# A change to a kernel

A Trainium2 kernel in Tile. Each change is traced through the code before it is run; then its result is given, and at the end why.

## The inputs

From the reference program:

~~~python
D_MODEL = 2048
BATCH = 1
SEQ = 256
DEPTH = 1
D_SSM = 1024
SSM_GROUP = 16
N_SSM_GROUPS = D_SSM // SSM_GROUP
SSM_STATE = 64
DT_MIN = 1e-3
DT_MAX = 1e-1
N_HEADS = 8
HEAD_DIM = 128
D_ATT = N_HEADS * HEAD_DIM
Q_BLOCK = 128
N_BRANCHES = 2
D_IN_PROJ = D_SSM + 3 * D_ATT + N_BRANCHES * D_MODEL
N_EXPERT_GROUPS = 4
EXPERTS_PER_GROUP = 8
N_EXPERTS = N_EXPERT_GROUPS * EXPERTS_PER_GROUP
TOP_K_IN_GROUP = 2
D_FF_EXPERT = 512
EPS = 1e-6
kernel_name = "hybrid_s5_stickbreaking_hmoe_block"
~~~

The reference program's inputs, by name, type and shape:

~~~text
x: float32 [1, 256, 2048]
attn_norm_g: float32 [1, 2048]
w_in: float32 [1, 2048, 8192]
lambda_re: float32 [1, 64, 64]
lambda_im: float32 [1, 64, 64]
log_dt: float32 [1, 64]
ssm_b_re: float32 [1, 64, 64, 16]
ssm_b_im: float32 [1, 64, 64, 16]
ssm_c_re: float32 [1, 64, 16, 64]
ssm_c_im: float32 [1, 64, 16, 64]
ssm_d: float32 [1, 1024]
w_glu: float32 [1, 1024, 1024]
q_norm_g: float32 [1, 128]
k_norm_g: float32 [1, 128]
w_branch_ssm: float32 [1, 1024, 2048]
w_branch_att: float32 [1, 1024, 2048]
w_out: float32 [1, 2048, 2048]
ffn_norm_g: float32 [1, 2048]
router_group_w: float32 [1, 2048, 4]
router_group_b: float32 [1, 4]
router_expert_w: float32 [1, 2048, 32]
router_expert_b: float32 [1, 32]
expert_w_gate: float32 [1, 32, 2048, 512]
expert_w_up: float32 [1, 32, 2048, 512]
expert_w_down: float32 [1, 32, 512, 2048]
~~~

## The kernel

This version passes the check below.

~~~python
import math
from contextlib import ExitStack
import concourse.bass as bass
import concourse.tile as tile
from concourse import mybir
from concourse._compat import with_exitstack
from concourse.masks import make_identity
F32 = mybir.dt.float32
F32R = mybir.dt.float32r
I32 = mybir.dt.int32
AF = mybir.ActivationFunctionType
OP = mybir.AluOpType
AX = mybir.AxisListType
PSUM = bass.MemoryType.PSUM
P = 128
T = 256
D = 2048
EPS = 1e-6
NE = 32
CAP = 32
BIG = 1.0e4
NEG = -1.0e30
MAGIC = 12582912.0
@with_exitstack
def hybrid_block(ctx, tc, A, out):
    nc = tc.nc
    vec, act, pe, sp, pool = nc.vector, nc.scalar, nc.tensor, nc.sync, nc.gpsimd
    U = [ctx.enter_context(tc.tile_pool(name=f"u{i}", bufs=1)) for i in range(10)]
    def unit(i, shape, dt, name):
        return U[i].tile(shape, dt, name=name, tag="u")
    def slot(h, shape, dt, name):
        return U[6].tile(shape, dt, name=name, tag=f"h{h}")
    cp = ctx.enter_context(tc.tile_pool(name="cp", bufs=1))
    wctx = ExitStack()
    wp = wctx.enter_context(tc.tile_pool(name="wp", bufs=3))
    pacc = ctx.enter_context(tc.tile_pool(name="pacc", bufs=4, space=PSUM))
    pbg = ctx.enter_context(tc.tile_pool(name="pbg", bufs=2, space=PSUM))
    ctx.enter_context(tc.manual_schedule())
    def acc_tile(name="acc"):
        return pacc.tile([P, 512], F32, name=name, tag="acc")
    def bg_tile(k):
        return pbg.tile([P, 512], F32, name="bg" + "ab"[k], tag="bg" + "ab"[k])
    blocks = []
    def add_block(src, nk, begin, mm, fin):
        blocks.append((src, nk, begin, mm, fin))
    subs = []
    raw_t, hl_t = {}, {}
    def dma(i):
        if i >= len(subs):
            return
        src, s = subs[i][:2]
        raw_t[i] = wp.tile([P, 2, 512], F32, name="raw", tag="raw")
        sp.dma_start(raw_t[i], src[:, 2 * s:2 * s + 2, :])
    def split(i):
        if i >= len(subs):
            return
        raw = raw_t.pop(i)
        h = wp.tile([P, 2, 512], F32R, name="wh", tag="wh")
        l = wp.tile([P, 2, 512], F32R, name="wl", tag="wl")
        act.copy(h, raw)
        vec.tensor_tensor(l, raw, h, op=OP.subtract)
        hl_t[i] = (h, l)
    xh = unit(0, [P, 16, T], F32R, "xh")
    xl = unit(1, [P, 16, T], F32R, "xl")
    xT = unit(4, [P, 16, T], F32, "xT")
    g1 = cp.tile([P, 16], F32, name="g1")
    small = cp.tile([P, 3, 32], F32, name="lamdt")
    dsk = cp.tile([P, 8], F32, name="dsk")
    qkg = cp.tile([P, 2], F32, name="qkg")
    g2 = cp.tile([P, 16], F32, name="g2")
    wrg = cp.tile([P, 16, 36], F32, name="wrg")
    rbias = cp.tile([P, 36], F32, name="rbias")
    ident = cp.tile([P, P], F32, name="ident")
    make_identity(nc, ident)
    ones = cp.tile([P, P], F32, name="ones")
    pool.memset(ones, 1.0)
    uge = cp.tile([P, P], F32, name="uge")
    pool.affine_select(out=uge, in_=ones, pattern=[[-1, P]], compare_op=OP.is_ge, fill=0.0,
                       base=0, channel_multiplier=1)
    ult = cp.tile([P, P], F32, name="ult")
    pool.affine_select(out=ult, in_=ones, pattern=[[1, P]], compare_op=OP.is_gt, fill=0.0,
                       base=0, channel_multiplier=-1)
    nmask = cp.tile([P, P], F32, name="nmask")
    pool.memset(nmask, 0.0)
    pool.affine_select(out=nmask, in_=nmask, pattern=[[1, P]], compare_op=OP.is_gt, fill=NEG,
                       base=0, channel_multiplier=-1)
    iota = cp.tile([P, 32], F32, name="iota")
    pool.iota(iota, pattern=[[1, 32]], base=0, channel_multiplier=0, allow_small_or_imprecise_dtypes=True)
    iotan = cp.tile([P, 32], F32, name="iotan")
    vec.tensor_scalar(iotan, iota, -BIG, None, op0=OP.add)
    desc = cp.tile([P, 8], F32, name="desc")
    vec.tensor_scalar(desc, iota[:, 0:8], -1.0, 8.0, op0=OP.mult, op1=OP.add)
    def rsqrt(y, v, t):
        act.activation(t, v, AF.Sqrt)
        vec.reciprocal(y, t)
        vec.tensor_tensor(t, y, y, op=OP.mult)
        vec.tensor_tensor(t, t, v, op=OP.mult)
        vec.tensor_scalar(t, t, -0.5, 1.5, op0=OP.mult, op1=OP.add)
        vec.tensor_tensor(y, y, t, op=OP.mult)
    rstd = cp.tile([P, 2], F32, name="rstd")
    rstdB = cp.tile([P, T], F32, name="rstdB")
    uy = unit(2, [P, 2, 8, T], F32, "uy")
    uT, yT = uy[:, 0], uy[:, 1]
    prog = {"step": 0}
    def b_orient(src, nk, lh, ll, fin, flag=None):
        st = {}
        def begin():
            if flag:
                need(flag)
            st["a"] = [acc_tile() for _ in range(2)]
        def mm(s, h, l):
            for kk in range(2):
                k = 2 * s + kk
                for t in range(2):
                    a = st["a"][t]
                    tt = slice(t * P, t * P + P)
                    pe.matmul(a, lh(k)[:, tt], h[:, kk], start=(k == 0), stop=False)
                    pe.matmul(a, lh(k)[:, tt], l[:, kk], start=False, stop=False)
                    pe.matmul(a, ll(k)[:, tt], h[:, kk], start=False, stop=(k == nk - 1))
        add_block(src, nk, begin, mm, lambda: fin(st["a"]))
    def a_orient(src, nk, rh, rl, fin, banks, flag=None):
        st = {}
        def begin():
            if flag:
                need(flag)
            st["a"] = banks()
        def mm(s, h, l):
            for kk in range(2):
                k = 2 * s + kk
                for m in range(4):
                    a = st["a"][m][:, 0:T]
                    mc = slice(m * P, m * P + P)
                    pe.matmul(a, h[:, kk, mc], rh(k), start=(k == 0), stop=False)
                    pe.matmul(a, h[:, kk, mc], rl(k), start=False, stop=False)
                    pe.matmul(a, l[:, kk, mc], rh(k), start=False, stop=(k == nk - 1))
        add_block(src, nk, begin, mm, lambda: fin(st["a"]))
    acc4 = lambda: [acc_tile() for _ in range(4)]
    bg4 = lambda: [bg_tile(0), bg_tile(0), bg_tile(1), bg_tile(1)]
    def u_fin(n):
        def f(a):
            for m in range(4):
                vec.tensor_tensor(uT[:, 4 * n + m, :], a[m][:, 0:T], rstdB, op=OP.mult)
            if n == 1:
                prog["u"] = True
        return f
    for n in range(2):
        a_orient(A["win"][n], 16, lambda k: xh[:, k], lambda k: xl[:, k], u_fin(n), bg4 if n == 0 else acc4)
    S = {}
    def qkv_fin(which, half):
        def f(a):
            if which == 0 and half == 0:
                S["vq"] = unit(9, [P, 4, 1024], F32, "vq")
                S["qk"] = unit(3, [P, 2, 2, 1024], F32, "qk")
            if which == 2 and half == 0:
                S["v"] = S["vq"][:, 0:2]
            for t in range(2):
                dst = (S["v"][:, t] if which == 2 else S["qk"][:, which, t])[:, 512 * half:512 * half + 512]
                act.activation(dst, a[t], AF.Copy, scale=rstd[:, t:t + 1])
            prog[("qkv", which, half)] = True
        return f
    for which in range(3):
        for half in range(2):
            b_orient(A["win"][2 + 2 * which + half], 16, lambda k: xh[:, k], lambda k: xl[:, k], qkv_fin(which, half))
    def gate_fin(which, n):
        def f(a):
            if n == 0:
                need("qkT" if which == 1 else "att")
                S["gate", which] = unit(3 if which == 1 else 4, [P, 2, D], F32, f"gate{which}")
            for t in range(2):
                act.activation(S["gate", which][:, t, 512 * n:512 * n + 512], a[t], AF.Sigmoid,
                               scale=rstd[:, t:t + 1])
        return f
    for n in range(4):
        b_orient(A["win"][12 + n], 16, lambda k: xh[:, k], lambda k: xl[:, k], gate_fin(1, n))
    YA = {}
    def att_fin(n):
        def f(a):
            c = slice(512 * n, 512 * n + 512)
            for t in range(2):
                g = S["gate", 1][:, t, c]
                vec.tensor_tensor(g, a[t], g, op=OP.mult)
        return f
    for n in range(4):
        b_orient(A["wba"][n], 8, lambda k: YA[k][0], lambda k: YA[k][1], att_fin(n), "att")
    for n in range(4):
        b_orient(A["win"][8 + n], 16, lambda k: xh[:, k], lambda k: xl[:, k], gate_fin(0, n))
    def glu_fin(n):
        def f(a):
            if n == 0:
                ys = unit(7, [P, 2, 8, T], F32R, "ys")
                S["ys"] = (ys[:, 0], ys[:, 1])
            for m in range(4):
                b = 4 * n + m
                act.activation(uT[:, b], a[m][:, 0:T], AF.Sigmoid)
                vec.tensor_tensor(uT[:, b], uT[:, b], yT[:, b], op=OP.mult)
                act.copy(S["ys"][0][:, b], uT[:, b])
                vec.tensor_tensor(S["ys"][1][:, b], uT[:, b], S["ys"][0][:, b], op=OP.subtract)
        return f
    for n in range(2):
        a_orient(A["wglu"][n], 8, lambda k: S["z"][0][:, k], lambda k: S["z"][1][:, k], glu_fin(n), acc4, "z")
    def ssm_fin(n):
        def f(a):
            c = slice(512 * n, 512 * n + 512)
            if n == 0:
                S["mh"] = unit(0, [P, 16, T], F32R, "mh")
                S["ml"] = unit(1, [P, 16, T], F32R, "ml")
            for t in range(2):
                g = S["gate", 0][:, t, c]
                m = S["gate", 1][:, t, c]
                vec.tensor_tensor(g, a[t], g, op=OP.mult)
                vec.tensor_tensor(m, m, g, op=OP.add)
            for t in range(2):
                later(1, lambda t=t: merge_tr(n, t))
        return f
    def merge_tr(n, t):
        ps = bg_tile(t)
        for i in range(4):
            k = 4 * n + i
            pe.transpose(ps[:, P * i:P * i + P], S["gate", 1][:, t, P * k:P * k + P], ident)
        tt = slice(P * t, P * t + P)
        pv = ps.rearrange("p (i c) -> p i c", i=4)
        act.copy(S["mh"][:, 4 * n:4 * n + 4, tt], pv)
        vec.tensor_tensor(S["ml"][:, 4 * n:4 * n + 4, tt], pv, S["mh"][:, 4 * n:4 * n + 4, tt], op=OP.subtract)
    for n in range(4):
        b_orient(A["wbs"][n], 8, lambda k: S["ys"][0][:, k], lambda k: S["ys"][1][:, k], ssm_fin(n))
    ssq = cp.tile([P, 2, 4], F32, name="ssq")
    def out_fin(n):
        def f(a):
            c = slice(512 * n, 512 * n + 512)
            x2 = S["x2"]
            if n == 0:
                xt2 = unit(2, [P, 4, 4, T], F32, "xt2")
                S["xt2"] = [xt2[:, i] for i in range(4)]
                S["lg"] = [bg_tile(1), bg_tile(1)]
            for t in range(2):
                vec.tensor_tensor(x2[:, t, c], x2[:, t, c], a[t], op=OP.add)
            for t in range(2):
                later(1, lambda t=t: x2_tr(n, t))
            for t in range(2):
                later(2, lambda t=t: route_mm(n, t))
        return f
    def x2_tr(n, t):
        ps = bg_tile(0)
        for i in range(4):
            k = 4 * n + i
            pe.transpose(ps[:, P * i:P * i + P], S["x2"][:, t, P * k:P * k + P], ident)
        act.copy(S["xt2"][n][:, :, P * t:P * t + P], ps.rearrange("p (i c) -> p i c", i=4))
        junk = slot(n, [P, 512], F32, "junk")
        act.activation(junk, S["x2"][:, t, 512 * n:512 * n + 512], AF.Square, accum_out=ssq[:, t, n:n + 1])
    def route_mm(n, t):
        for i in range(4):
            k = 4 * n + i
            pe.matmul(S["lg"][t][:, 0:36], S["xt2"][n][:, i, P * t:P * t + P], wrg[:, k], start=(k == 0), stop=(k == 15))
    for n in range(4):
        b_orient(A["wout"][n], 16, lambda k: S["mh"][:, k], lambda k: S["ml"][:, k], out_fin(n))
    for bi, (src, nk, begin, mm, fin) in enumerate(blocks):
        for s in range(nk // 2):
            subs.append((src, s, nk, begin, mm, fin))
    def x_prep(c):
        ks = slice(4 * c, 4 * c + 4)
        for k in range(4 * c, 4 * c + 4):
            vec.tensor_scalar(xT[:, k], xT[:, k], g1[:, k:k + 1], None, op0=OP.mult)
        act.copy(xh[:, ks], xT[:, ks])
        vec.tensor_tensor(xl[:, ks], xT[:, ks], xh[:, ks], op=OP.subtract)
    sp.dma_start(g1, A["g1"])
    sp.dma_start(xT[:, 0:4], A["xT"][:, 0:4])
    dma(0)
    dma(1)
    for c in range(1, 4):
        sp.dma_start(xT[:, 4 * c:4 * c + 4], A["xT"][:, 4 * c:4 * c + 4])
        if c == 1:
            dma(2)
    x_prep(0)
    split(0)
    dma(3)
    split(1)
    dma(4)
    BC = unit(8, [P, 8, 32, 16], F32, "BC")
    xtok = unit(3, [P, 2, D], F32, "xtok")
    def side_loads():
        pool.dma_start(small, A["lamdt"])
        pool.dma_start(BC[:, 0:4], A["bc"])
        for t in range(2):
            pool.dma_start(xtok[:, t], A["x"][t])
        pool.dma_start(dsk, A["ssm_d"])
        pool.dma_start(qkg, A["qkg"])
        pool.dma_start(g2, A["g2"])
        pool.dma_start(wrg, A["wr"])
        pool.dma_start(rbias, A["rb"])
    rtmp = cp.tile([P, 3, 2], F32, name="rtmp")
    def init_stats():
        side_loads()
        for _ in range(3):
            yield 0
        for t in range(2):
            act.activation(xtok[:, t], xtok[:, t], AF.Square, accum_out=rtmp[:, 0, t:t + 1])
        vec.tensor_scalar(rtmp[:, 1], rtmp[:, 0], 1.0 / D, EPS, op0=OP.mult, op1=OP.add)
        rsqrt(rstd, rtmp[:, 1], rtmp[:, 2])
        yield 2.0
        ps = bg_rst = acc_tile("rsb")
        for t in range(2):
            pe.transpose(ps[:, P * t:P * t + P], rstd[:, t:t + 1].to_broadcast([P, P]), ident)
        vec.tensor_copy(rstdB, ps[:, 0:T])
        yield 0.5
        vec.tensor_tensor(wrg, wrg, g2[:, :, None].to_broadcast([P, 16, 36]), op=OP.mult)
        vec.tensor_scalar(qkg[:, 0:1], qkg[:, 0:1], float(P) ** -0.5, None, op0=OP.mult)
        yield 0.8
    coef = [cp.tile([P, 2, 2, 16], F32, name=f"coef{h}") for h in range(2)]
    prod = [cp.tile([P, 2, 2, 16], F32, name=f"prod{h}") for h in range(2)]
    def ssm():
        sm = unit(7, [P, 40, 32], F32, "sm")
        smi = cp.tile([P, 32], I32, name="smi")
        cnt = [0]
        def new():
            cnt[0] += 1
            return sm[:, cnt[0] - 1]
        def tt(o, a, b, op):
            vec.tensor_tensor(o, a, b, op=op)
            return o
        def mul(a, b, o=None):
            return tt(new() if o is None else o, a, b, OP.mult)
        def dexp(x):
            xc, n, r, p = new(), new(), new(), new()
            vec.tensor_scalar(xc, x, -87.0, 88.0, op0=OP.max, op1=OP.min)
            vec.tensor_scalar(n, xc, 1.0 / math.log(2.0), MAGIC, op0=OP.mult, op1=OP.add)
            vec.tensor_scalar(n, n, -MAGIC, None, op0=OP.add)
            vec.scalar_tensor_tensor(r, n, -0.693359375, xc, op0=OP.mult, op1=OP.add)
            vec.scalar_tensor_tensor(r, n, 2.12194440e-4, r, op0=OP.mult, op1=OP.add)
            vec.tensor_scalar(p, r, 1.0 / 5040, None, op0=OP.mult)
            for c in (1.0 / 720, 1.0 / 120, 1.0 / 24, 1.0 / 6, 0.5, 1.0):
                vec.scalar_tensor_tensor(p, p, c, r, op0=OP.add, op1=OP.mult)
            vec.tensor_scalar(p, p, 1.0, None, op0=OP.add)
            vec.tensor_scalar(n, n, 127.0, 8388608.0, op0=OP.add, op1=OP.mult)
            vec.tensor_copy(smi, n)
            return mul(p, smi.bitcast(F32))
        lr, li, ldt = small[:, 0], small[:, 1], small[:, 2]
        dt = dexp(ldt)
        yield 2.5
        mag = dexp(mul(lr, dt))
        yield 2.5
        th, n, r, sn, sh = mul(li, dt), new(), new(), new(), new()
        vec.tensor_scalar(n, th, 1.0 / (2 * math.pi), MAGIC, op0=OP.mult, op1=OP.add)
        vec.tensor_scalar(n, n, -MAGIC, None, op0=OP.add)
        vec.scalar_tensor_tensor(r, n, -6.28125, th, op0=OP.mult, op1=OP.add)
        vec.scalar_tensor_tensor(r, n, -(2 * math.pi - 6.28125), r, op0=OP.mult, op1=OP.add)
        vec.tensor_scalar(r, r, 3.1415925, -3.1415925, op0=OP.min, op1=OP.max)
        act.activation(sn, r, AF.Sin)
        act.activation(sh, r, AF.Sin, scale=0.5)
        cs = mul(sh, sh)
        vec.tensor_scalar(cs, cs, -2.0, 1.0, op0=OP.mult, op1=OP.add)
        ar, ai = mul(mag, cs), mul(mag, sn)
        yield 2.5
        den, t = mul(lr, lr), mul(li, li)
        tt(den, den, t, OP.add)
        vec.reciprocal(den, den)
        nr = new()
        vec.tensor_scalar(nr, ar, -1.0, None, op0=OP.add)
        cr, ci, t2 = mul(nr, lr), mul(ai, lr), new()
        tt(cr, cr, mul(ai, li, t), OP.add)
        tt(ci, ci, mul(nr, li, t2), OP.subtract)
        mul(cr, den, cr)
        mul(ci, den, ci)
        a2r, a2i = mul(ar, ar), mul(ar, ai)
        tt(a2r, a2r, mul(ai, ai, t), OP.subtract)
        vec.tensor_scalar(a2i, a2i, 2.0, None, op0=OP.mult)
        for h in range(2):
            hs = slice(16 * h, 16 * h + 16)
            vec.tensor_copy(coef[h][:, 0, 0], a2r[:, hs])
            vec.tensor_copy(coef[h][:, 0, 1], a2i[:, hs])
            vec.tensor_scalar(coef[h][:, 1, 0], a2i[:, hs], -1.0, None, op0=OP.mult)
            vec.tensor_copy(coef[h][:, 1, 1], a2r[:, hs])
        yield 3.5
        def bc(a):
            return a[:, :, None].to_broadcast([P, 32, 16])
        bre, bim, t1, t2 = (BC[:, 4 + i] for i in range(4))
        BBD = unit(9, [P, 4, 32, 32], F32, "BBD")
        CBD = unit(5, [P, 4, 32, 32], F32, "CBD")
        pool.memset(BBD.rearrange("p a b c -> p (a b c)"), 0.0)
        pool.memset(CBD.rearrange("p a b c -> p (a b c)"), 0.0)
        def diag(X, s, g):
            return X[64 * g:64 * g + 64, s, :, 16 * g:16 * g + 16]
        def part(a, g):
            return a[64 * g:64 * g + 64]
        Br, Bi, Cr, Ci = (BC[:, i] for i in range(4))
        tt(t1, Br, bc(cr), OP.mult)
        tt(t2, Bi, bc(ci), OP.mult)
        tt(bre, t1, t2, OP.subtract)
        yield 1.8
        tt(t1, Bi, bc(cr), OP.mult)
        tt(t2, Br, bc(ci), OP.mult)
        tt(bim, t1, t2, OP.add)
        for g in range(2):
            act.copy(diag(BBD, 0, g), part(bre, g))
            act.copy(diag(BBD, 1, g), part(bim, g))
        yield 1.8
        for (s, x0, x1, op) in ((2, bre, bim, OP.subtract), (3, bim, bre, OP.add)):
            tt(t1, x0, bc(ar), OP.mult)
            tt(t2, x1, bc(ai), OP.mult)
            for g in range(2):
                tt(diag(BBD, s, g), part(t1, g), part(t2, g), op)
            yield 2.4
        for g in range(2):
            act.copy(diag(CBD, 0, g), part(Cr, g))
            act.mul(diag(CBD, 1, g), part(Ci, g), -1.0)
        tt(t1, Cr, bc(ar), OP.mult)
        tt(t2, Ci, bc(ai), OP.mult)
        for g in range(2):
            tt(diag(CBD, 2, g), part(t1, g), part(t2, g), OP.subtract)
        yield 2.4
        tt(t1, Cr, bc(ai), OP.mult)
        tt(t2, Ci, bc(ar), OP.mult)
        for g in range(2):
            vec.scalar_tensor_tensor(diag(CBD, 3, g), part(t1, g), -1.0, part(t2, g), op0=OP.mult, op1=OP.subtract)
        yield 2.4
        yield 0
        BT = unit(4, [P, 8, 4, P], F32, "BT")
        for b in range(8):
            ps = bg_tile(1)
            for s in range(4):
                pe.transpose(ps[:, P * s:P * s + P], BBD[:, s, 4 * b:4 * b + 4, :].rearrange("p a c -> p (a c)"), ident)
            act.copy(BT[:, b], ps.rearrange("p (s c) -> p s c", s=4))
            yield 0.7
        CB = cp.tile([P, 8, 32], F32, name="CB")
        ps = bg_tile(1)
        for b in range(8):
            for j in range(4):
                for s in range(2):
                    pe.matmul(ps[32 * j:32 * j + 32, 32 * b:32 * b + 32], BBD[:, s, 4 * b + j], CBD[:, s, 4 * b + j],
                              start=(s == 0), stop=(s == 1), tile_position=(0, 32 * j))
            if b % 4 == 3:
                yield 1.0
        act.copy(CB, ps[:, 0:T].rearrange("p (b c) -> p b c", b=8))
        while "u" not in prog:
            yield 0
        yield 0
        Vs = [unit(7 + h, [P, P, 2, 16], F32, f"Vs{h}") for h in range(2)]
        for b in range(8):
            tiles = [bg_tile(0), bg_tile(0), bg_tile(1), bg_tile(1)]
            for ri in range(2):
                for (s, par) in ((2 + ri, 0), (ri, 1)):
                    for j in range(4):
                        js = slice(32 * j, 32 * j + 32)
                        pe.matmul(tiles[j][:, P * ri:P * ri + P], BT[js, b, s], uT[js, b, par::2],
                                  start=(par == 0), stop=(par == 1), tile_position=(32 * j, 0))
            for j in range(4):
                src = tiles[j][:, 0:T].rearrange("p (r c) -> p c r", r=2)
                dst = Vs[b // 4][:, :, :, 4 * (b % 4) + j]
                act.copy(dst, src)
            yield 0
        for c in range(1, P):
            for h in range(2):
                X = Vs[h]
                vec.tensor_tensor(prod[h], X[:, c - 1][:, :, None, :].to_broadcast([P, 2, 2, 16]), coef[h], op=OP.mult)
            for h in range(2):
                vec.tensor_tensor(Vs[h][:, c], Vs[h][:, c], prod[h][:, 0], op=OP.add)
            for h in range(2):
                vec.tensor_tensor(Vs[h][:, c], Vs[h][:, c], prod[h][:, 1], op=OP.add)
            yield 0.69
        yield 0
        for b in range(8):
            ps = bg_tile(0)
            X = Vs[b // 4]
            for par in (1, 0):
                for si in range(3 if par == 0 else 2):
                    for j in range(4):
                        js = slice(32 * j, 32 * j + 32)
                        i = 4 * (b % 4) + j
                        if par == 1:
                            pe.matmul(ps[js, P:2 * P], CBD[:, si, 4 * b + j], X[:, :, si, i],
                                      start=(si == 0), stop=(si == 1), tile_position=(0, 32 * j))
                        elif si == 0:
                            pe.matmul(ps[js, 0:P], CB[js, b], uT[js, b, 0::2], start=True, stop=False,
                                      tile_position=(32 * j, 32 * j))
                        else:
                            pe.matmul(ps[js, 1:P], CBD[:, 1 + si, 4 * b + j], X[:, 0:P - 1, si - 1, i],
                                      start=False, stop=(si == 2), tile_position=(0, 32 * j))
            pt = lambda a: a.rearrange("p (c t) -> p t c", t=2)
            vec.scalar_tensor_tensor(pt(yT[:, b]), pt(uT[:, b]), dsk[:, b:b + 1],
                                     ps[:, 0:T].rearrange("p (t c) -> p t c", t=2), op0=OP.mult, op1=OP.add)
            yield 0.4
        prog["y"] = True
        zz = unit(5, [P, 2, 8, T], F32R, "zz")
        S["z"] = (zz[:, 0], zz[:, 1])
        c0 = math.sqrt(2.0 / math.pi) * 0.044715
        for b in range(0, 8, 2):
            y, w = yT[:, b:b + 2], uT[:, b:b + 2]
            act.activation(w, y, AF.Square)
            vec.scalar_tensor_tensor(w, w, 1.0 / 0.044715, y, op0=OP.add, op1=OP.mult)
            act.activation(w, w, AF.Tanh, scale=c0)
            vec.tensor_scalar(y, y, 0.5, None, op0=OP.mult)
            vec.scalar_tensor_tensor(y, w, 1.0, y, op0=OP.add, op1=OP.mult)
            act.copy(S["z"][0][:, b:b + 2], y)
            vec.tensor_tensor(S["z"][1][:, b:b + 2], y, S["z"][0][:, b:b + 2], op=OP.subtract)
            yield 2.0
        prog["z"] = True
    hst = cp.tile([P, 3, 2, 2, 8], F32, name="hst")
    def attention():
        while ("qkv", 1, 1) not in prog:
            yield 0
        yield 0
        qk = S["qk"]
        for a in range(2):
            for t in range(2):
                sq = S["vq"][:, 2 + t].rearrange("p (h d) -> p h d", h=8)
                act.activation(S["vq"][:, 2 + t], qk[:, a, t], AF.Square)
                vec.tensor_reduce(hst[:, 0, a, t], sq, axis=AX.X, op=OP.add)
                yield 1.1
        vec.tensor_scalar(hst[:, 0], hst[:, 0], 1.0 / P, EPS, op0=OP.mult, op1=OP.add)
        rsqrt(hst[:, 1], hst[:, 0], hst[:, 2])
        yield 1.5
        yield 0
        for a in range(2):
            for t in range(2):
                q3 = qk[:, a, t].rearrange("p (h d) -> p h d", h=8)
                vec.tensor_tensor(q3, q3, hst[:, 1, a, t][:, :, None].to_broadcast([P, 8, P]), op=OP.mult)
                yield 1.1
        yield 0
        QT = [slot(h, [P, 2, T], F32, f"qkT{h}") for h in range(8)]
        for h in range(8):
            ps = bg_tile(1)
            for a in range(2):
                for t in range(2):
                    pe.transpose(ps[:, T * a + P * t:T * a + P * t + P], qk[:, a, t, P * h:P * h + P], ident)
            for a in range(2):
                act.activation(QT[h][:, a], ps[:, T * a:T * a + T], AF.Copy, scale=qkg[:, a:a + 1])
            yield 0.6
        prog["qkT"] = True
        while ("qkv", 2, 1) not in prog:
            yield 0
        v = S["v"]
        AT = unit(4, [P, 3, 2, 512], F32, "AT")
        for h0 in range(0, 8, 2):
            z, e, s = AT[:, 0], AT[:, 1, :, 0:384], AT[:, 2, :, 0:384]
            for i in range(2):
                h = h0 + i
                ps = bg_tile(1)
                pe.matmul(ps[:, 0:T], QT[h][:, 1, 0:P], QT[h][:, 0], start=True, stop=True)
                pe.matmul(ps[:, T:T + P], QT[h][:, 1, P:T], QT[h][:, 0, P:T], start=True, stop=True)
                act.copy(z[:, i, P:T], ps[:, P:T])
                vec.tensor_tensor(z[:, i].rearrange("p (a b) -> p a b", a=2)[:, :, 0:P],
                                  ps.rearrange("p (a b) -> p a b", a=2)[:, :, 0:P],
                                  nmask[:, None, :].to_broadcast([P, 2, P]), op=OP.add)
                yield 0.5
            zz = z[:, :, 0:384]
            act.activation(e, zz, AF.Abs)
            act.activation(e, e, AF.Exp, scale=-1.0)
            act.activation(e, e, AF.Ln, bias=1.0)
            yield 0.8
            vec.scalar_tensor_tensor(s, zz, 0.0, e, op0=OP.max, op1=OP.add)
            yield 1.0
            yield 0
            for i in range(2):
                ps = bg_tile(0)
                pe.matmul(ps[:, 0:T], uge, s[:, i, 0:T], start=True, stop=False)
                pe.matmul(ps[:, P:T], ones, s[:, i, T:384], start=False, stop=True)
                pe.matmul(ps[:, T:384], uge, s[:, i, T:384], start=True, stop=True)
                vec.tensor_tensor(zz[:, i], zz[:, i], ps[:, 0:384], op=OP.subtract)
                yield 0.6
            act.activation(e, zz, AF.Exp)
            yield 0
            yield 0
            ps = bg_tile(1)
            for i in range(2):
                h = h0 + i
                vs = slice(P * h, P * h + P)
                pe.matmul(ps[:, T * i:T * i + T], v[:, 0, vs], e[:, i, 0:T], start=True, stop=False)
                pe.matmul(ps[:, T * i + P:T * i + T], v[:, 1, vs], e[:, i, T:384], start=False, stop=True)
            for i in range(2):
                h = h0 + i
                y = slot(h, [P, 2, T], F32R, f"ya{h}")
                act.copy(y[:, 0], ps[:, T * i:T * i + T])
                vec.tensor_tensor(y[:, 1], ps[:, T * i:T * i + T], y[:, 0], op=OP.subtract)
                YA[h] = (y[:, 0], y[:, 1])
            yield 0.8
        prog["att"] = True
    ring = [U[i] for i in (8, 5, 7, 4, 3, 1)]
    pieces = [(e, i) for e in range(NE) for i in range(6)]
    ptile = {}
    nextp = [0]
    def load_piece():
        n = nextp[0]
        if n >= len(pieces):
            return
        e, i = pieces[n]
        tl = ring[n % len(ring)].tile([P, 4, 1024], F32, name="ew", tag="u")
        if i < 4:
            sp.dma_start(tl, A["wgu"][e][:, 4 * i:4 * i + 4, :])
        else:
            sp.dma_start(tl, A["wd"][e][:, 4 * (i - 4):4 * (i - 4) + 4, :])
        ptile[e, i] = tl
        nextp[0] += 1
    gens = [init_stats(), attention(), ssm()]
    pend = []
    def later(d, f):
        pend.append((prog["step"] + d, f))
    def run_pend():
        k = 0
        while k < len(pend):
            if pend[k][0] <= prog["step"]:
                pend.pop(k)[1]()
            else:
                k += 1
    def need(flag):
        while flag not in prog:
            assert gens
            for g in list(gens):
                if next(g, None) is None:
                    gens.remove(g)
    credit = 0.0
    nsub = len(subs)
    first_out = nsub - 32
    for i in range(nsub):
        prog["step"] = i
        src, s, nk, begin, mm, fin = subs[i]
        if i in (1, 3, 5):
            x_prep((i + 1) // 2)
        split(i + 2)
        dma(i + 5)
        if s == 0:
            begin()
        h, l = hl_t.pop(i)
        mm(s, h, l)
        run_pend()
        if s == nk // 2 - 1:
            fin()
        credit = min(credit + 1.45, 1.45)
        for g in list(gens):
            while credit > 0:
                c = next(g, None)
                if c is None:
                    gens.remove(g)
                    break
                if c == 0:
                    break
                credit -= c
        if i == first_out - 24:
            S["x2"] = unit(9, [P, 2, D], F32, "x2")
            for t in range(2):
                sp.dma_start(S["x2"][:, t], A["x"][t])
        if i >= first_out + 2 and i % 5 == 0 and nextp[0] < 5:
            load_piece()
    while pend:
        prog["step"] += 1
        run_pend()
    x2 = S["x2"]
    wctx.close()
    rt = ctx.enter_context(tc.tile_pool(name="rt", bufs=1, reuse_waits="tile"))
    w2 = ctx.enter_context(tc.tile_pool(name="w2", bufs=1, reuse_waits="tile"))
    ring.append(w2)
    r2 = cp.tile([P, 4, 2], F32, name="r2")
    vec.tensor_reduce(r2[:, 0], ssq, axis=AX.X, op=OP.add)
    vec.tensor_scalar(r2[:, 1], r2[:, 0], 1.0 / D, EPS, op0=OP.mult, op1=OP.add)
    rsqrt(r2[:, 2], r2[:, 1], r2[:, 3])
    rs2 = r2[:, 2]
    lg = rt.tile([P, 2, 36], F32, name="lgs")
    for t in range(2):
        vec.scalar_tensor_tensor(lg[:, t], S["lg"][t][:, 0:36], rs2[:, t:t + 1], rbias, op0=OP.mult, op1=OP.add)
    R1 = rt.tile([P, 12, 2], F32, name="R1")
    R4 = rt.tile([P, 3, 2, 4], F32, name="R4")
    R8 = rt.tile([P, 6, 2, 8], F32, name="R8")
    R32 = rt.tile([P, 5, 2, 4, 8], F32, name="R32")
    def bcl(a, n):
        return a[:, :, None].to_broadcast([P, 2, n])
    def first_max(oh, x, m, tmp, one, n):
        vec.tensor_reduce(m, x, axis=AX.X, op=OP.max)
        vec.tensor_tensor(tmp, x, bcl(m, n), op=OP.is_equal)
        vec.tensor_tensor(tmp, tmp, desc[:, None, 8 - n:8].to_broadcast([P, 2, n]), op=OP.mult)
        vec.tensor_reduce(one, tmp, axis=AX.X, op=OP.max)
        vec.tensor_tensor(oh, tmp, bcl(one, n), op=OP.is_equal)
    gl = lg[:, :, 0:4]
    oh_g = R4[:, 0]
    first_max(oh_g, gl, R1[:, 0], R4[:, 1], R1[:, 1], 4)
    vec.tensor_tensor(R4[:, 2], gl, bcl(R1[:, 0], 4), op=OP.subtract)
    act.activation(R4[:, 2], R4[:, 2], AF.Exp)
    el4 = lg[:, :, 4:36].rearrange("p t (g e) -> p t g e", g=4)
    ohb = oh_g[:, :, :, None].to_broadcast([P, 2, 4, 8])
    vec.tensor_tensor(R32[:, 0], el4, ohb, op=OP.mult)
    el = R8[:, 0]
    vec.tensor_reduce(el, R32[:, 0].rearrange("p t g e -> p t e g"), axis=AX.X, op=OP.add)
    oh1, oh2 = R8[:, 1], R8[:, 2]
    first_max(oh1, el, R1[:, 2], R8[:, 3], R1[:, 3], 8)
    vec.scalar_tensor_tensor(el, oh1, NEG, el, op0=OP.mult, op1=OP.add)
    first_max(oh2, el, R1[:, 4], R8[:, 3], R1[:, 5], 8)
    vec.tensor_tensor(R8[:, 4], oh1, oh2, op=OP.add)
    vec.tensor_tensor(R32[:, 1], ohb, R8[:, 4][:, :, None, :].to_broadcast([P, 2, 4, 8]), op=OP.mult)
    vec.tensor_tensor(R1[:, 6], R1[:, 4], R1[:, 2], op=OP.subtract)
    act.activation(R1[:, 6], R1[:, 6], AF.Exp)
    M = R32[:, 1].rearrange("p t g e -> p t (g e)")
    rk = bg_tile(1)
    pe.matmul(rk[:, 0:32], ult, M[:, 0], start=True, stop=True)
    pe.matmul(rk[:, 32:64], ult, M[:, 1], start=True, stop=False)
    pe.matmul(rk[:, 32:64], ones, M[:, 0], start=False, stop=True)
    pe.matmul(rk[:, 64:96], ones, M[:, 0], start=True, stop=False)
    pe.matmul(rk[:, 64:96], ones, M[:, 1], start=False, stop=True)
    vec.tensor_reduce(R1[:, 7], R4[:, 2], axis=AX.X, op=OP.add)
    vec.tensor_reduce(R1[:, 8], R4[:, 2], axis=AX.X, op=OP.max)
    vec.tensor_scalar(R1[:, 9], R1[:, 6], 1.0, None, op0=OP.add)
    vec.tensor_tensor(R1[:, 9], R1[:, 9], R1[:, 7], op=OP.mult)
    vec.reciprocal(R1[:, 9], R1[:, 9])
    vec.tensor_tensor(R1[:, 9], R1[:, 9], R1[:, 8], op=OP.mult)
    vec.tensor_tensor(R1[:, 10], R1[:, 9], R1[:, 6], op=OP.mult)
    vec.tensor_tensor(oh1, oh1, bcl(R1[:, 9], 8), op=OP.mult)
    vec.tensor_tensor(oh2, oh2, bcl(R1[:, 10], 8), op=OP.mult)
    vec.tensor_tensor(R8[:, 5], oh1, oh2, op=OP.add)
    vec.tensor_tensor(R32[:, 2], ohb, R8[:, 5][:, :, None, :].to_broadcast([P, 2, 4, 8]), op=OP.mult)
    G = R32[:, 2].rearrange("p t g e -> p t (g e)")
    rank = rk[:, 0:64].rearrange("p (t e) -> p t e", t=2)
    slotv = R32[:, 3].rearrange("p t g e -> p t (g e)")
    vec.scalar_tensor_tensor(slotv, M, -BIG, rank, op0=OP.mult, op1=OP.add)
    Go = R32[:, 4].rearrange("p t g e -> p t (g e)")
    vec.scalar_tensor_tensor(Go, rank, float(CAP), G, op0=OP.is_ge, op1=OP.mult)
    OV = rt.tile([P, 3, 32], F32, name="OV")
    vec.tensor_scalar(OV[:, 0], rk[:, 64:96], float(CAP), None, op0=OP.is_gt)
    vec.tensor_copy(OV[:, 1], OV[:, 0])
    sh = 1
    while sh < 32:
        vec.tensor_copy(OV[:, 2], OV[:, 1])
        vec.tensor_tensor(OV[:, 1, sh:], OV[:, 2, sh:], OV[:, 2, :32 - sh], op=OP.add)
        sh *= 2
    ovn = rt.tile([P, 1], F32, name="ovn")
    vec.tensor_copy(ovn, OV[:, 1, 31:32])
    vec.tensor_tensor(OV[:, 1], OV[:, 1], OV[:, 0], op=OP.mult)
    OL = rt.tile([1, 32, 32], F32, name="OL")
    one_row = lambda a: a[0:1, None, :].to_broadcast([1, 32, 32])
    io1 = rt.tile([1, 32], F32, name="io1")
    vec.tensor_scalar(io1, iota[0:1], 1.0, None, op0=OP.add)
    vec.tensor_tensor(OL, one_row(OV[:, 1]), io1[:, :, None].to_broadcast([1, 32, 32]), op=OP.is_equal)
    vec.tensor_tensor(OL, OL, one_row(iota), op=OP.mult)
    olf = rt.tile([1, 33], F32, name="olf")
    vec.tensor_reduce(olf[:, 1:33], OL, axis=AX.X, op=OP.add)
    vec.tensor_copy(olf[:, 0:1], ovn[0:1])
    oli = rt.tile([1, 33], I32, name="oli")
    vec.tensor_copy(oli, olf)
    accv = unit(0, [P, 2, D], F32, "accv")
    XB = unit(2, [P, 2, 16, P], F32, "XB")
    XE = [None, None]
    SC = [None, None]
    def gather(q):
        EQ = slot(0, [P, 2, 4, 32], F32, "EQ")
        SL = slot(1, [P, 2, P], F32, "SL")
        es = slice(4 * q, 4 * q + 4)
        vec.tensor_tensor(EQ, slotv[:, :, es][:, :, :, None].to_broadcast([P, 2, 4, 32]),
                          iotan[:, None, None, :].to_broadcast([P, 2, 4, 32]), op=OP.is_equal)
        EQf = EQ.rearrange("p t e c -> p t (e c)")
        for t in range(2):
            vec.tensor_scalar(SL[:, t], EQf[:, t], rs2[:, t:t + 1], None, op0=OP.mult)
        vec.tensor_tensor(EQ, EQ, G[:, :, es][:, :, :, None].to_broadcast([P, 2, 4, 32]), op=OP.mult)
        X = XB[:, q % 2]
        for k4 in range(4):
            ps = bg_tile(0)
            for i in range(4):
                k = 4 * k4 + i
                for t in range(2):
                    pe.matmul(ps[:, P * i:P * i + P], x2[:, t, P * k:P * k + P], SL[:, t], start=(t == 0), stop=(t == 1))
            vec.tensor_tensor(X[:, 4 * k4:4 * k4 + 4], ps.rearrange("p (i c) -> p i c", i=4),
                              g2[:, 4 * k4:4 * k4 + 4, None].to_broadcast([P, 4, P]), op=OP.mult)
        ps = bg_tile(1)
        for t in range(2):
            pe.transpose(ps[:, P * t:P * t + P], EQf[:, t], ident)
        sc = slot(2 + q % 2, [P, T], F32, "sc")
        act.copy(sc, ps[:, 0:T])
        XE[q % 2], SC[q % 2] = X, sc
    Y4 = [None]
    def expert(e):
        q, i = divmod(e, 4)
        X = XE[q % 2]
        gu = acc_tile()
        for k in range(16):
            w = ptile[e, k // 4]
            for j in range(4):
                pe.matmul(gu[32 * j:32 * j + 32, 0:T], X[:, k, 32 * i:32 * i + 32], w[:, k % 4, T * j:T * j + T],
                          start=(k == 0), stop=(k == 15), tile_position=(0, 32 * j))
            if k % 4 == 3:
                load_piece()
        sg = slot(4 + e % 2, [P, P], F32, "sg")
        act.activation(sg, gu[:, 0:P], AF.Silu)
        vec.tensor_tensor(sg, sg, gu[:, P:T], op=OP.mult)
        ht = bg_tile(1)
        pe.transpose(ht[:, 0:P], sg, ident)
        hT = slot(6 + e % 2, [P, P], F32, "hT")
        act.copy(hT, ht[:, 0:P])
        dn = acc_tile()
        for j in range(4):
            w = ptile[e, 4 + j // 2].rearrange("p a b -> p (a b)").rearrange("p (j c) -> p j c", j=2)
            for c in range(4):
                pe.matmul(dn[32 * c:32 * c + 32, :], hT[:, 32 * j:32 * j + 32], w[:, j % 2, 512 * c:512 * c + 512],
                          start=(j == 0), stop=(j == 3), tile_position=(0, 32 * c))
            if j % 2 == 1:
                load_piece()
        if i == 0:
            Y4[0] = rt.tile([P, D], F32, name="Y4")
        for c in range(4):
            dst, srcp = Y4[0][32 * i:32 * i + 32, 512 * c:512 * c + 512], dn[32 * c:32 * c + 32, :]
            if c % 2:
                vec.tensor_copy(dst, srcp)
            else:
                act.copy(dst, srcp)
    def scatter(q):
        for t in range(2):
            for n in range(4):
                ps = acc_tile()
                pe.matmul(ps, SC[q % 2][:, P * t:P * t + P], Y4[0][:, 512 * n:512 * n + 512], start=True, stop=True)
                c = slice(512 * n, 512 * n + 512)
                vec.tensor_tensor(accv[:, t, c], (x2 if q == 0 else accv)[:, t, c], ps, op=OP.add)
    while nextp[0] < len(ring):
        load_piece()
    gather(0)
    for e in range(NE):
        expert(e)
        if e % 4 == 2 and e < NE - 4:
            gather(e // 4 + 1)
        if e % 4 == 3:
            scatter(e // 4)
    XO = unit(3, [P, 16, T], F32, "XO")
    WO = [unit(u, [P, 4, 1024], F32, f"WO{u}") for u in (4, 5, 7, 2)]
    hO = unit(8, [P, 2, 512], F32, "hO")
    hOT = unit(1, [P, 4, T], F32, "hOT")
    novr = nc.values_load(oli[0:1, 0:1], min_val=0, max_val=15)
    with tc.For_i(0, novr) as it:
        er = nc.values_load(oli[0:1, bass.ds(it + 1, 1)], min_val=0, max_val=NE - 1)
        gp = [acc_tile() for _ in range(4)]
        for k4 in range(4):
            sp.dma_start(WO[k4], A["wgu"][bass.ds(er, 1), :, 4 * k4:4 * k4 + 4, :].rearrange("a p k c -> p (a k) c"))
            for t in range(2):
                ps = bg_tile(0)
                for i in range(4):
                    k = 4 * k4 + i
                    pe.transpose(ps[:, P * i:P * i + P], x2[:, t, P * k:P * k + P], ident)
                vec.tensor_tensor(XO[:, 4 * k4:4 * k4 + 4, P * t:P * t + P], ps.rearrange("p (i c) -> p i c", i=4),
                                  g2[:, 4 * k4:4 * k4 + 4, None].to_broadcast([P, 4, P]), op=OP.mult)
            for i in range(4):
                k = 4 * k4 + i
                for t in range(2):
                    for hf in range(2):
                        pe.matmul(gp[2 * t + hf], XO[:, k, P * t:P * t + P], WO[k4][:, i, 512 * hf:512 * hf + 512],
                                  start=(k == 0), stop=(k == 15))
        for t in range(2):
            for hf in range(2):
                g4 = gp[2 * t + hf].rearrange("p (j s c) -> p j s c", j=2, s=2)
                h4 = hO[:, t, T * hf:T * hf + T].rearrange("p (j c) -> p j c", j=2)
                act.activation(h4, g4[:, :, 0], AF.Silu, scale=rs2[:, t:t + 1])
                vec.scalar_tensor_tensor(h4, g4[:, :, 1], rs2[:, t:t + 1], h4, op0=OP.mult, op1=OP.mult)
            ps = bg_tile(1)
            for j in range(4):
                pe.transpose(ps[:, P * j:P * j + P], hO[:, t, P * j:P * j + P], ident)
            vec.tensor_copy(hOT[:, :, P * t:P * t + P], ps.rearrange("p (j c) -> p j c", j=4))
        for j2 in range(2):
            sp.dma_start(WO[j2], A["wd"][bass.ds(er, 1), :, 4 * j2:4 * j2 + 4, :].rearrange("a p k c -> p (a k) c"))
        for t in range(2):
            for n in range(4):
                ps = acc_tile()
                for j in range(4):
                    w = WO[j // 2].rearrange("p a b -> p (a b)").rearrange("p (j c) -> p j c", j=2)
                    pe.matmul(ps, hOT[:, j, P * t:P * t + P], w[:, j % 2, 512 * n:512 * n + 512],
                              start=(j == 0), stop=(j == 3))
                c = slice(512 * n, 512 * n + 512)
                vec.scalar_tensor_tensor(accv[:, t, c], ps, Go[:, t, bass.ds(er, 1)], accv[:, t, c],
                                         op0=OP.mult, op1=OP.add)
    for t in range(2):
        sp.dma_start(out[t], accv[:, t])
def _layout(inputs):
    import numpy as np
    g = {k: np.asarray(v) for k, v in inputs.items()}
    c = np.ascontiguousarray
    def tiles(w):
        k, n = w.shape
        return c(w.reshape(k // P, P, n // 512, 512).transpose(2, 1, 0, 3))
    def pair(a):
        return a.reshape(32, 2, 64, -1).transpose(1, 2, 0, 3).reshape(P, 32, -1)
    x = g["x"].reshape(T, D)
    out = {
        "x": c(x.reshape(2, P, D)),
        "xT": c(x.T.reshape(16, P, T).transpose(1, 0, 2)),
        "g1": c(g["attn_norm_g"].reshape(16, P).T),
        "win": tiles(g["w_in"][0]),
        "lamdt": c(np.stack([pair(g["lambda_re"][0])[..., 0], pair(g["lambda_im"][0])[..., 0],
                             pair(np.repeat(g["log_dt"][0][:, None], 64, 1))[..., 0]], 1)),
        "bc": c(np.stack([pair(g["ssm_b_re"][0]), pair(g["ssm_b_im"][0]),
                          pair(g["ssm_c_re"][0].transpose(0, 2, 1)), pair(g["ssm_c_im"][0].transpose(0, 2, 1))], 1)),
        "ssm_d": c(g["ssm_d"].reshape(8, P).T),
        "qkg": c(np.stack([g["q_norm_g"][0], g["k_norm_g"][0]], 1)),
        "wglu": tiles(g["w_glu"][0]),
        "wbs": tiles(g["w_branch_ssm"][0]),
        "wba": tiles(g["w_branch_att"][0]),
        "wout": tiles(g["w_out"][0]),
        "g2": c(g["ffn_norm_g"].reshape(16, P).T),
        "wr": c(np.concatenate([g["router_group_w"][0], g["router_expert_w"][0]], 1).reshape(16, P, 36).transpose(1, 0, 2)),
        "rb": c(np.broadcast_to(np.concatenate([g["router_group_b"][0], g["router_expert_b"][0]])[None], (P, 36))),
        "wgu": c(np.stack([g["expert_w_gate"][0].reshape(NE, 16, P, 4, P), g["expert_w_up"][0].reshape(NE, 16, P, 4, P)], 4)
                 .transpose(0, 2, 1, 3, 4, 5).reshape(NE, P, 16, 1024)),
        "wd": c(g["expert_w_down"][0].reshape(NE, 4, P, D).transpose(0, 2, 1, 3).reshape(NE, P, 8, 1024)),
    }
    return out
def kernel(**inputs):
    import concourse.bacc as _bacc
    import concourse.tile as _tile
    from concourse.bass_utils import run_bass_kernel_spmd as _run
    arrays = _layout(inputs)
    nc = _bacc.Bacc("TRN2", target_bir_lowering=False, num_devices=1)
    aps = {n: nc.dram_tensor(n, a.shape, mybir.dt.from_np(a.dtype), kind="ExternalInput").ap() for n, a in arrays.items()}
    out = nc.dram_tensor("out", (2, P, D), F32, kind="ExternalOutput").ap()
    with _tile.TileContext(nc) as tc:
        hybrid_block(tc, aps, out)
    r = _run(nc, [arrays], core_ids=[0])
    return r.results[0]["out"].reshape(1, T, D)
~~~

## The check

Each version is built for the chip and then run in the instruction-level simulator with its race detector on. The run must end, and the outputs must be finite and agree with the reference within bounds. A version can fail by a data race, a semaphore race, a deadlock, NaN or inf, wrong values, a read of memory that it has not written, or a refusal by the build. The simulator fills memory that was never written with NaN and refuses most reads of bytes that still belong to an earlier tile. Tile gives a tile its slot at its first write; tiles of one tag take their slots in the order in which the code first writes them, while other ready work may be reordered; a deadlock over slots is found when the kernel is built.

## Change 1, to the kernel above

~~~diff
--- before.py
+++ after.py
@@ -21,10 +21,44 @@
 BIG = 1.0e4
 NEG = -1.0e30
 MAGIC = 12582912.0
+class Meter:
+    def __init__(self, eng, load, key):
+        self.eng, self.load, self.key = eng, load, key
+    def __getattr__(self, name):
+        f = getattr(self.eng, name)
+        def call(out, *args, **kw):
+            n = 1
+            for d in out.shape[1:]:
+                n *= d
+            if self.key == "vec":
+                fast = name in ("tensor_scalar", "tensor_copy")
+                size = n
+                if name == "tensor_reduce":
+                    size = 1
+                    for d in args[0].shape[1:]:
+                        size *= d
+                t = 0.065 + size * (0.00055 if fast else 0.00105)
+            elif self.key == "act":
+                t = 0.1 + n * 0.00085
+            elif name == "transpose":
+                t = 0.11
+            elif args[1].dtype == F32R:
+                t = max(n, 256) / 2400.0
+            else:
+                t = 4 * n / 2400.0 * (out.shape[0] / 128.0)
+                if out.shape[0] == P and n <= 256:
+                    t += 0.107
+            self.load[self.key] += t
+            return f(out, *args, **kw)
+        return call
 @with_exitstack
 def hybrid_block(ctx, tc, A, out):
     nc = tc.nc
-    vec, act, pe, sp, pool = nc.vector, nc.scalar, nc.tensor, nc.sync, nc.gpsimd
+    load = {"vec": 0.0, "act": 0.0, "pe": 0.0}
+    vec = Meter(nc.vector, load, "vec")
+    act = Meter(nc.scalar, load, "act")
+    pe = Meter(nc.tensor, load, "pe")
+    sp, pool = nc.sync, nc.gpsimd
     U = [ctx.enter_context(tc.tile_pool(name=f"u{i}", bufs=1)) for i in range(10)]
     def unit(i, shape, dt, name):
         return U[i].tile(shape, dt, name=name, tag="u")
@@ -278,10 +312,7 @@
     BC = unit(8, [P, 8, 32, 16], F32, "BC")
     xtok = unit(3, [P, 2, D], F32, "xtok")
     def side_loads():
-        pool.dma_start(small, A["lamdt"])
         pool.dma_start(BC[:, 0:4], A["bc"])
-        for t in range(2):
-            pool.dma_start(xtok[:, t], A["x"][t])
         pool.dma_start(dsk, A["ssm_d"])
         pool.dma_start(qkg, A["qkg"])
         pool.dma_start(g2, A["g2"])
@@ -289,9 +320,15 @@
         pool.dma_start(rbias, A["rb"])
     rtmp = cp.tile([P, 3, 2], F32, name="rtmp")
     def init_stats():
+        pool.dma_start(small, A["lamdt"])
+        pool.dma_start(xtok[:, 0], A["x"][0])
+        yield 0
+        yield 0
+        pool.dma_start(xtok[:, 1], A["x"][1])
+        yield 0
+        yield 0
         side_loads()
-        for _ in range(3):
-            yield 0
+        yield 0
         for t in range(2):
             act.activation(xtok[:, t], xtok[:, t], AF.Square, accum_out=rtmp[:, 0, t:t + 1])
         vec.tensor_scalar(rtmp[:, 1], rtmp[:, 0], 1.0 / D, EPS, op0=OP.mult, op1=OP.add)
@@ -606,7 +643,8 @@
             for g in list(gens):
                 if next(g, None) is None:
                     gens.remove(g)
-    credit = 0.0
+    SLACK = 2.0
+    load["vec"] = load["act"] = load["pe"] = 0.0
     nsub = len(subs)
     first_out = nsub - 32
     for i in range(nsub):
@@ -623,16 +661,18 @@
         run_pend()
         if s == nk // 2 - 1:
             fin()
-        credit = min(credit + 1.45, 1.45)
-        for g in list(gens):
-            while credit > 0:
-                c = next(g, None)
-                if c is None:
-                    gens.remove(g)
-                    break
-                if c == 0:
-                    break
-                credit -= c
+        idle = set()
+        while len(idle) < len(gens):
+            g = next(g for g in gens if g not in idle)
+            if load["vec"] > load["pe"] + SLACK or load["act"] > load["pe"] + SLACK:
+                break
+            c = next(g, None)
+            if c is None:
+                gens.remove(g)
+            elif c == 0:
+                idle.add(g)
+        load["vec"] = max(load["vec"], load["pe"] - SLACK)
+        load["act"] = max(load["act"], load["pe"] - SLACK)
         if i == first_out - 24:
             S["x2"] = unit(9, [P, 2, D], F32, "x2")
             for t in range(2):
~~~

### Trace

1. Hunks in order.
 - `Meter` wraps the Vector, Scalar and Tensor engines. Each call adds an estimated time to `load` and then issues the same instruction. It touches no buffer.
 - `vec`, `act` and `pe` become meters; `sp` and `pool` stay bare.
 - `side_loads` loses the `small` and `xtok` loads. It keeps `BC[:, 0:4]`, `dsk`, `qkg`, `g2`, `wrg` and `rbias`.
 - `init_stats` now starts with `small` and `xtok[:, 0]`, then two `yield 0`, then `xtok[:, 1]`, two more `yield 0`, `side_loads()`, one `yield 0`, and only then the squares.
 - `credit` is replaced by `SLACK = 2.0` and a reset of the three loads before the main loop.
 - The generator loop now stops when `load["vec"]` or `load["act"]` exceeds `load["pe"] + SLACK`. Afterwards both are raised to at least `pe - SLACK`.

2. Meter call forms. Does any call lack a positional output or the argument that the meter inspects? `pe.matmul(a, h[:, kk, mc], rh(k), ...)` gives out = `a` and `args[1]` = `rh(k)`, a slice of `xh` with dtype F32R. `vec.tensor_reduce(m, x, ...)` has `args[0]`. `act.mul(diag(...), part(...), -1.0)` is positional. The keyword form `out=uge` is used only on `pool`, which is not wrapped. The wrapper passes every argument on, so operand legality is unchanged.

3. Pace of the Tensor side. In block 0 (`a_orient`, nk = 16, steps i = 0 to 7), one step issues 2 kk x 4 m x 3 = 24 matmuls with n = 256 and F32R. Each costs 256/2400 = 0.1067, so `load["pe"]` grows by 2.56 per step.

4. Fixed Vector load per step. `split` issues a subtract over [P, 2, 512]: 0.065 + 1024 x 0.00105 = 1.14. At i = 1, 3, 5, `x_prep` adds four `tensor_scalar` of 256 (4 x 0.206 = 0.82) and a subtract of 1024 (1.14), 1.96 in all. The Scalar load is about 0.97 per copy and stays below the Vector load.

5. Who writes `rstdB`, and who reads it first? The writer is `vec.tensor_copy(rstdB, ps[:, 0:T])` in `init_stats`. Before it stand five `yield 0` and one `yield 2.0`. A zero puts the generator in `idle` for that step, so five steps go to zeros, and a sixth step that admits generators can do the squares and continue to the copy. The first reader is `u_fin(0)`: `vec.tensor_tensor(uT[:, 4 * n + m, :], a[m][:, 0:T], rstdB, op=OP.mult)`. It runs through `fin()` at i = 7, ahead of that step's generator loop. Steps 0 to 6 offer seven chances, so at most one may be missed.

6. First trip, i = 0. After `split(2)`, vec = 1.14; pe = 2.56, limit 4.56. `init_stats` issues `small` and `xtok[:, 0]` and goes idle. `attention` goes idle on `("qkv", 1, 1)`. `ssm` runs. Its first `dexp` on 32-element rows costs about 1.47 (vec 2.61), and the next section, a `mul` and a `dexp`, about 1.56 (vec 4.17). That is still below 4.56, so the sine section adds 0.92 and vec = 5.09. The loop breaks. `small` was issued ahead of its readers in this trip, so that dependency is tracked.

7. i = 1. `x_prep(1)` and `split(3)` bring vec to 5.09 + 1.96 + 1.14 = 8.20. pe = 5.12, limit 7.12. The test is met before any `next`, so the loop breaks at once: first miss.

8. i = 2. vec = 9.34, limit 9.68. `init_stats` takes its second zero. `ssm` runs the coefficient section, about 2.33, so vec = 11.67 and the loop breaks.

9. i = 3: vec = 11.67 + 3.10 = 14.77 against 12.24, a miss. i = 4: 15.91 against 14.80, a miss. i = 5: 19.02 against 17.36, a miss. i = 6: 20.16 against 19.92, a miss. The clamp `max(load["vec"], load["pe"] - SLACK)` only raises, so no excess is forgiven. Even if the narrow i = 6 case went the other way, four misses remain where one is allowed.

10. i = 7. `init_stats` has been advanced only twice, and `xtok[:, 1]` is not yet requested. After `mm`, `fin()` issues the four multiplies that read `rstdB`. Could a guard force the generator forward? The `a_orient` call for these blocks passes no `flag`, so `begin` calls no `need`, and `u_fin` has none. Under `manual_schedule` no unseen reordering can be counted on, and a dependency on a write traced later cannot supply this read. `rstdB` is a `cp` tile with no earlier writer. The read meets memory never written.

11. The replaced scheduler, for contrast: three zeros at i = 0 to 2, squares at i = 3 (credit 1.45 - 2.0 = -0.55), the copy at i = 4 (credit 0.90). It stood before i = 7 because a zero-only generator was visited on every step with positive credit.

12. `BC`, the other moved load. `ssm` reads `Br` in `tt(t1, Br, bc(cr), OP.mult)` in the section after the coefficients. At i = 7, vec = 21.30 + 4 x 0.334 = 22.64 against 22.48, so the loop breaks. At i = 8, block 1 starts, vec = 23.78 and the limit is 25.04. `init_stats` then makes only its third advance (`xtok[:, 1]`), while `ssm` resumes and reads `BC[:, 0]`, whose DMA sits in `side_loads` two advances later. This is a second unwritten read, later than the first.

13. Remaining places. `need` for the later flags still drives generators to completion, so `att`, `z` and `qkT` stay guarded. `xtok` and `qk` share U[3], and `qk` is first written at a QKV fin, long after block 0; the fault comes first. No semaphore is hand-written here, and the diff changes no PSUM pool.

14. Weighing. The emission order is fixed by Python arithmetic, so the `rstdB` read at i = 7 is certain, with the `BC` read behind it. Both are reads of bytes that nothing has written; NaN in outputs would only be the consequence. The forecast is a failure by a read of unwritten memory at `u_fin(0)`.

Verdict before the run: it reads memory that it has not written, or goes out of bounds (chance of passing: 4 in 100).

### Result

The version deadlocked.

~~~text
DeadlockException: Deadlock detected!
Tile raw_711 (needed by I-712, InstDMACopy from kernel.py::87) is waiting for a slot of tag 'raw' (without tag= or offset=, a tile's tag is its name) of pool 'wp' (bufs=3); all of that tag's slots are held by raw_596, raw_636, raw_666.
Tile rsb_701 (needed by I-702, InstMatmult from kernel.py::52) is waiting for a slot of tag 'acc' of pool 'pacc' (bufs=4); all of that tag's slots are held by acc_519, acc_520, acc_521, acc_522.
Tile wh_741 (needed by I-743, InstTensorCopy from kernel.py::52) is waiting for a slot of tag 'wh' (without tag= or offset=, a tile's tag is its name) of pool 'wp' (bufs=3); all of that tag's slots are held by wh_632, wh_662, wh_707.
If the tiles on a line above must be live at the same time, raise bufs= for their tag or give some of them another tag.
  line 942, in kernel: with _tile.TileContext(nc) as tc:
~~~

## Trying a fix

The message's root is its second line: rsb_701, the target of the transposes in `init_stats`, waits for an `acc` slot while acc_519 to acc_522 hold all four. These are the banks that block 1 takes by `acc4` at step 8. They are free only after `u_fin(1)` at step 15, and block 1's remaining matmuls stand behind rsb_701 in the Tensor queue. raw_711 and wh_741 wait behind it. Block 0 uses `bg4`, so the old scheduler reached rsb safely. The new overload test breaks before any `next`, so `init_stats` starves, as steps 7 to 9 count. `u_fin(0)` would also read unwritten `rstdB`. A repair must finish `init_stats` before step 7: exempting it from that test does both. `BC`, moved behind five advances, needs a flag before its reader.

~~~diff
--- before.py
+++ after.py
@@ -319,4 +319,5 @@
         pool.dma_start(wrg, A["wr"])
         pool.dma_start(rbias, A["rb"])
+        prog["side"] = True
     rtmp = cp.tile([P, 3, 2], F32, name="rtmp")
     def init_stats():
@@ -419,4 +420,6 @@
         def part(a, g):
             return a[64 * g:64 * g + 64]
+        while "side" not in prog:
+            yield 0
         Br, Bi, Cr, Ci = (BC[:, i] for i in range(4))
         tt(t1, Br, bc(cr), OP.mult)
@@ -628,4 +631,5 @@
         nextp[0] += 1
     gens = [init_stats(), attention(), ssm()]
+    stats = gens[0]
     pend = []
     def later(d, f):
@@ -665,5 +669,5 @@
         while len(idle) < len(gens):
             g = next(g for g in gens if g not in idle)
-            if load["vec"] > load["pe"] + SLACK or load["act"] > load["pe"] + SLACK:
+            if g is not stats and (load["vec"] > load["pe"] + SLACK or load["act"] > load["pe"] + SLACK):
                 break
             c = next(g, None)
~~~

`init_stats` now takes its five zeros at steps 0 to 4 and runs to its end at step 5. There `acc` is unused, and `rstdB` is written before `u_fin(0)`. The flag keeps `ssm` off `BC` until its load is issued. The main risk is the meter's later order: `BBD` should be read out near step 20, before `vq` takes U[9]. Later phases are held by `need`. Chance of passing: 83 in 100.

The patched version passed the check.

The pass confirms that `init_stats` reaches its `acc` tile clear of block 1; the patched version was not run on a chip. It cures the fault and gives up the load limit for that generator. The `BC` flag was not tested alone. "needs a flag before its reader" is too strong: by the meter's count, `init_stats` sets `prog["side"]` at i = 4, while `ssm` is held by the load test from i = 3 to i = 7 and reaches the flag only later. At this pace the flag never makes `ssm` wait; it guards against another pace. With the `BC` flag kept, a flag set after the `rstdB` copy, with `need` ahead of `u_fin(0)`, should also do. So "must finish `init_stats` before step 7" is false: only that copy must come first. "Behind five advances" is false: four zeros precede `side_loads()`, in the fifth.

## Why change 1 failed

The deciding rule comes from the message, the stated slot rule and `manual_schedule`: a tile gets its slot at its first write, in code order, and under `manual_schedule` a write that must wait for a slot holds up the work behind it in its queue. If the release depends on that work, no order exists. Before the change the credit rule reached the tile at i = 6, while block 0 held only `bg` banks.

On a chip. The build stops while the instructions are being ordered, so no program exists and nothing reaches a chip.

The trace in hindsight. Step 13 says rightly that "the diff changes no PSUM pool", but it stopped there: the moment at which `acc_tile("rsb")` is requested moved. Its claim that `need` "still drives generators to completion" is also false, since `need` stops as soon as its flag is set. Step 9 had shown the generator late, and step 12 stopped at i = 8 without following it to its request.

Continuing the count gives vec against limit: 26.73 against 27.60 at i = 9, 29.68 against 30.16 at i = 10, a miss at i = 11 (33.23 against 32.72), and 34.37 against 35.28 at i = 12. There the request falls inside block 1.

Step 14 is false in its forecast: it took the `rstdB` read of step 10 for the failure that would be reported. The slot cycle stops the build, so that read was never reported. The early reads of `rstdB` at i = 7 and `BC` at i = 8 do follow from the code but were not run. The patched version has neither: `g is not stats` lets the generator advance at every step until it ends, ahead of `u_fin(0)`, and so issues the `BC` load at i = 4, before `ssm` reaches its reader; `while "side" not in prog` makes that order independent of the pace.

Step 11 miscounted the old scheduler, because it left out the credit that `ssm` spends. With `ssm` taking 2.5 at i = 0, 1 and 3, the credit is negative at i = 2 and 4. The three zeros fall at i = 0, 1 and 3, the squares at i = 5 and the copy at i = 6, one step ahead of `u_fin(0)`.

To carry over. When a change alters the pace of generators interleaved with a fixed instruction stream, find the step at which each now requests a tile, and compare it with the steps at which the main stream holds every slot of that tag. A late producer found this way should be followed to its allocation as well as to its first reader.
